# A change to a kernel

A Trainium2 kernel in Tile. Each change is traced through the code before it is run; then its result is given, and at the end why.

## The inputs

From the reference program:

~~~python
D_MODEL = 1024
BATCH = 1
SEQ = 512
DEPTH = 1
D_FF = 2816
NORM_EPS = 1e-6
SSD_HEAD_DIM = 64
SSD_HEADS = D_MODEL // SSD_HEAD_DIM
SSD_WIDTH = SSD_HEADS * SSD_HEAD_DIM
SSD_GROUPS = 2
SSD_STATE = 128
SSD_CONV = 4
SSD_CHUNK = 128
ATT_QK_DIM = 64
ATT_V_DIM = 2 * ATT_QK_DIM
ATT_HEADS = D_MODEL // ATT_V_DIM
ATT_WIDTH = ATT_HEADS * ATT_V_DIM
ATT_BLOCK = 128
MIX_WIDTH = SSD_WIDTH + ATT_WIDTH
CONV_CH = SSD_WIDTH + 2 * SSD_GROUPS * SSD_STATE
QK_WIDTH = ATT_HEADS * 2 * ATT_QK_DIM
IN_SIZES = (SSD_WIDTH, CONV_CH, SSD_HEADS, QK_WIDTH, QK_WIDTH, ATT_WIDTH)
IN_WIDTH = SSD_WIDTH + CONV_CH + SSD_HEADS + 2 * QK_WIDTH + ATT_WIDTH
kernel_name = "hymba_ssd_diffattn_macaron"
_drawn_inputs = setup_inputs
def setup_inputs(seed: int = 0) -> dict:
    key = jax.random.key(seed)
    ks = jax.random.split(key, 24)
    f32 = jnp.float32
    def nrm(k, shape, scale):
        return jax.random.normal(k, shape, f32) * scale
    def gain(k, shape):
        return 1.0 + 0.02 * jax.random.normal(k, shape, f32)
    dt0 = jnp.exp(jax.random.uniform(ks[9], (DEPTH, SSD_HEADS), f32, math.log(1e-3), math.log(1e-1)))
    dt_bias = dt0 + jnp.log(-jnp.expm1(-dt0))
    return {
        "x": jax.random.normal(ks[0], (BATCH, SEQ, D_MODEL), f32),
        "ffn1_norm_w": gain(ks[1], (DEPTH, D_MODEL)),
        "ffn1_w_gate": nrm(ks[2], (DEPTH, D_MODEL, D_FF), D_MODEL ** -0.5),
        "ffn1_w_up": nrm(ks[3], (DEPTH, D_MODEL, D_FF), D_MODEL ** -0.5),
        "ffn1_w_down": nrm(ks[4], (DEPTH, D_FF, D_MODEL), D_FF ** -0.5),
        "mix_norm_w": gain(ks[5], (DEPTH, D_MODEL)),
        "w_in": nrm(ks[6], (DEPTH, D_MODEL, IN_WIDTH), D_MODEL ** -0.5),
        "conv_w": nrm(ks[7], (DEPTH, SSD_CONV, CONV_CH), SSD_CONV ** -0.5),
        "conv_b": nrm(ks[8], (DEPTH, CONV_CH), 0.02),
        "dt_bias": dt_bias,
        "a_log": jnp.log(jax.random.uniform(ks[10], (DEPTH, SSD_HEADS), f32, 1.0, 16.0)),
        "d_skip": gain(ks[11], (DEPTH, SSD_HEADS)),
        "ssd_norm_w": gain(ks[12], (DEPTH, SSD_WIDTH)),
        "q_norm_w": gain(ks[13], (DEPTH, ATT_QK_DIM)),
        "k_norm_w": gain(ks[14], (DEPTH, ATT_QK_DIM)),
        "lambda_q1": nrm(ks[15], (DEPTH, ATT_QK_DIM), 0.1),
        "lambda_k1": nrm(ks[16], (DEPTH, ATT_QK_DIM), 0.1),
        "lambda_q2": nrm(ks[17], (DEPTH, ATT_QK_DIM), 0.1),
        "lambda_k2": nrm(ks[18], (DEPTH, ATT_QK_DIM), 0.1),
        "attn_subln_w": gain(ks[19], (DEPTH, ATT_V_DIM)),
        "w_out": nrm(ks[20], (DEPTH, MIX_WIDTH, D_MODEL), MIX_WIDTH ** -0.5),
        "ffn2_norm_w": gain(ks[21], (DEPTH, D_MODEL)),
        "ffn2_w_gate": nrm(ks[22], (DEPTH, D_MODEL, D_FF), D_MODEL ** -0.5),
        "ffn2_w_up": nrm(ks[23], (DEPTH, D_MODEL, D_FF), D_MODEL ** -0.5),
        "ffn2_w_down": nrm(jax.random.fold_in(key, 99), (DEPTH, D_FF, D_MODEL), D_FF ** -0.5),
    }
def setup_inputs(seed=0):
    import zlib
    import numpy as np
    out = dict(_drawn_inputs(seed))
    spreads = {}
    factors = {'ffn1_norm_w': 4.838,
     'conv_b': 3.971,
     'd_skip': 6.116,
     'ssd_norm_w': 5.592,
     'q_norm_w': 6.53,
     'k_norm_w': 6.83,
     'lambda_k1': 3.233,
     'lambda_k2': 5.079,
     'attn_subln_w': 6.822,
     'ffn2_norm_w': 8.0}
    for name, (base, spread) in spreads.items():
        noise = np.random.default_rng([zlib.crc32(name.encode()), seed]).standard_normal(out[name].shape)
        drawn = base * np.exp(spread * noise) if base else spread * noise
        out[name] = __import__('jax').numpy.asarray(drawn.astype(out[name].dtype))
    for name, factor in factors.items():
        out[name] = (out[name] * factor).astype(out[name].dtype)
    return out
~~~

## The kernel

This version passes the check below. Parts that the changes do not touch are left out, as marked.

~~~python
from contextlib import ExitStack
import concourse.bass as bass
import concourse.tile as tile
from concourse import mybir
from concourse.masks import make_identity
from concourse._compat import with_exitstack
F32 = mybir.dt.float32
F32R = mybir.dt.float32r
BF16 = mybir.dt.bfloat16
I32 = mybir.dt.int32
AF = mybir.ActivationFunctionType
ALU = mybir.AluOpType
AX = mybir.AxisListType.X
PSUM = bass.MemoryType.PSUM
DRAM = bass.MemoryType.DRAM
P = 128
T = 512
NB = T // P
KD = 8
NF = 22
EPS = 1e-6
PARTS1 = (6, 6, 6, 4)
PARTS2 = (4, 6, 6, 6)
LAMBDA_INIT = 0.2
EARLY1, EARLY2 = 0, 2
WARM = 11
C_N1, C_NM, C_N2, C_CW, C_CB, C_SUB = 0, 8, 16, 24, 72, 84
NCOL = 85
R_DTB, R_AL, R_DS, R_SN, R_QW, R_KW, R_LQ1, R_LK1, R_LQ2, R_LK2 = (
    0, 16, 32, 48, 1072, 1136, 1200, 1264, 1328, 1392)
NROW = 1456
@with_exitstack
def hymba_layer(ctx: ExitStack, tc: tile.TileContext, xT, gu1, dn1, wxbc, wdt, wz, wv, wqk,
                wo, gu2, dn2, cols, rows, out):
    nc = tc.nc
    V, S, G, PE = nc.vector, nc.scalar, nc.gpsimd, nc.tensor
    const = ctx.enter_context(tc.tile_pool(name="const", bufs=1))
    wpool = ctx.enter_context(tc.tile_pool(name="wpool", bufs=4))
    dram = ctx.enter_context(tc.tile_pool(name="dram", bufs=1, space=DRAM))
    pspool = ctx.enter_context(tc.tile_pool(name="psum", bufs=8, space=PSUM))
    def pM(name, dt=F32):
        return pspool.tile([P, T], dt, tag="P", name=name)
# ... lines 43 to 59 left out
    def ffn_pieces(gu, dn, parts, early):
        lst = []
        for kind, a, b in ffn_plan(parts, early):
            if kind == "std":
                lst.append(("plain", gu[a, b], 1024))
            elif kind == "seven":
                lst.append(("seven", gu[a, b], gu[a + 1, b]))
            else:
                f, n = sum(parts[:a]), parts[a]
                lst.append(("plain", dn[b, :, f * P:(f + n) * P], n * P))
        return lst
# ... lines 71 to 84 left out
    pool_hi = [False]
    def load_raw(src, n):
        raw = wpool.tile([P, 1024], F32, tag="raw", name="raw", bufs=3)
        nc.sync.dma_start(raw[:, :n], src)
        return raw
    def split_part(raw, hi, lo, a, b):
        if pool_hi[0]:
            G.tensor_scalar(hi[:, a:b], raw[:, a:b], 1.0, 1.0, op0=ALU.mult, op1=ALU.mult)
        else:
            S.copy(hi[:, a:b], raw[:, a:b])
        V.tensor_sub(lo[:, a:b], raw[:, a:b], hi[:, a:b].bitcast(F32))
    def hi_lo():
        return wpool.tile([P, 1024], F32R, tag="whi", name="whi"), wpool.tile([P, 1024], F32R, tag="wlo", name="wlo")
    def split_w(raw, n):
        hi, lo = hi_lo()
        split_part(raw, hi, lo, 0, n)
        return hi, lo
    def prep(upto):
        while len(ready) < min(upto, len(pieces)):
            i = len(ready)
            if pieces[i][0] == "plain":
                _, src, n = pieces[i]
                ready.append(split_w(load_raw(src, n), n))
                continue
            r1, r2 = load_raw(pieces[i][1], 1024), load_raw(pieces[i][2], 1024)
            b11, b21, b12, b22 = r1[:, :512], r1[:, 512:], r2[:, :512], r2[:, 512:]
            n = scratch["n"]
            t = scratch["t"][:, n % 2] if n > 1 else scratch["hp"].tile([P, 2048], F32, tag="hp", name="tw0")
            scratch["n"] += 1
            t1, t3, t2, t4 = (t[:, q * 512:(q + 1) * 512] for q in range(4))
            V.tensor_sub(t1, b12, b11)
            V.tensor_sub(t3, b22, b12)
            V.tensor_sub(t2, b22, t1)
            V.tensor_sub(t4, t2, b21)
            ready.append([split_w(r1, 1024), split_w(t[:, :1024], 1024), split_w(t[:, 1024:], 1024),
                          split_w(b22, 512)])
    def piece(ahead=2):
        i = taken[0]
        taken[0] += 1
        prep(i + 1 + ahead)
        return ready[i]
    def blk(w, k, width=P):
        return w[:, k * width:(k + 1) * width]
    def mm3(ps, w, k, xh, xl, start, stop):
        hi, lo = blk(w[0], k), blk(w[1], k)
        PE.matmul(ps, lhsT=hi, rhs=xh, start=start, stop=False)
        PE.matmul(ps, lhsT=hi, rhs=xl, start=False, stop=False)
        PE.matmul(ps, lhsT=lo, rhs=xh, start=False, stop=stop)
    xpool_cm = tc.tile_pool(name="x1", bufs=1, side="right")
    xpool = xpool_cm.__enter__()
    x1 = [xpool.tile([P, T], F32, name=f"x1_{d}") for d in range(KD)]
    zeros = const.tile([P, T], BF16, name="zeros")
# ... lines 137 to 139 left out
        PE.matmul(warm, lhsT=zeros[:, :P], rhs=zeros, start=i == 0, stop=i == WARM - 1)
    col = const.tile([P, NCOL], F32, name="col")
    ident = const.tile([P, P], F32, name="ident")
    make_identity(nc, ident)
    identr = const.tile([P, P], F32R, name="identr")
    S.copy(identr, ident)
    identb = const.tile([P, P], BF16, name="identb")
    V.tensor_copy(identb, ident)
    ones = const.tile([P, P], F32, name="ones")
    G.memset(ones, 1.0)
    triu = const.tile([P, P], F32, name="triu")
    G.memset(triu, 1.0)
    G.affine_select(triu, triu, pattern=[[1, P]], compare_op=ALU.is_ge, fill=0.0, base=0,
                    channel_multiplier=-1)
    cmask = const.tile([P, P], BF16, name="cmask")
    G.memset(cmask, 0.0)
    G.affine_select(cmask, cmask, pattern=[[-1, P]], compare_op=ALU.is_ge, fill=-1e30, base=0,
                    channel_multiplier=1)
    epst = const.tile([P, 1], F32, name="epst")
    G.memset(epst, EPS)
    tiny = ctx.enter_context(tc.tile_pool(name="tiny", bufs=2))
    xn_cm = tc.tile_pool(name="xn", bufs=1)
    xnpool = xn_cm.__enter__()
    def rsqrt(dst, v, shape, tag):
        y = tiny.tile(shape, F32, tag=f"rs_y{tag}", name="rs_y")
        t = tiny.tile(shape, F32, tag=f"rs_t{tag}", name="rs_t")
        ti = t.bitcast(I32)
        V.tensor_scalar(ti, v.bitcast(I32), 1, None, op0=ALU.arith_shift_right)
        V.tensor_scalar(y.bitcast(I32), ti, -1, 0x5F3759DF, op0=ALU.mult, op1=ALU.add)
        for it in range(3):
            V.tensor_mul(t, y, y)
            V.scalar_tensor_tensor(t, t, -0.5, v, op0=ALU.mult, op1=ALU.mult)
            V.scalar_tensor_tensor(dst if it == 2 else y, t, 1.5, y, op0=ALU.add, op1=ALU.mult)
    class Normed:
        def __init__(self, pool, sqp, wcol, name):
            self.sqp, self.pool = sqp, pool
            self.xh = pool.tile([P, KD, T], F32R, tag="xnh", name=f"xh{name}")
            self.xl = pool.tile([P, KD, T], F32R, tag="xnl", name=f"xl{name}")
            self.wcol, self.name = wcol, name
            self.acc = const.tile([P, T], F32, tag="nacc", name=f"acc{name}")
            self.rbc = const.tile([P, T], F32, tag="rbc", name=f"rbc{name}")
        def add(self, d, x):
            self.split(d, x)
            self.square(d, x)
        def split(self, d, x):
            w = col[:, self.wcol + d:self.wcol + d + 1]
            S.activation(self.xh[:, d, :], x, AF.Copy, scale=w)
            V.scalar_tensor_tensor(self.xl[:, d, :], x, w, self.xh[:, d, :].bitcast(F32),
                                   op0=ALU.mult, op1=ALU.subtract)
        def square(self, d, x):
            if d == 0:
                S.activation(self.acc, x, AF.Square)
            else:
                first = self.name == "1"
                sq = pP("sq") if first else self.sqp.tile([P, T], F32, tag="sq", name="sq", bufs=1)
                S.activation(sq, x, AF.Square)
                (V if first else G).tensor_add(self.acc, sq, self.acc)
        def finish(self):
# ... lines 198 to 200 left out
            self.v = tiny.tile([P, NB], F32, tag="nv", name=f"v{self.name}")
            V.tensor_scalar(self.v, ps[:, :NB], 1.0 / 1024, EPS, op0=ALU.mult, op1=ALU.add)
            self.r = tiny.tile([P, NB], F32, tag="nr", name=f"r{self.name}")
# ... lines 204 to 216 left out
    pool_hi[0] = True
    for i in range(2):
        first.append(wpool.tile([P, 1024], F32, tag="raw", name="raw", bufs=3))
# ... lines 220 to 229 left out
    pool_hi[0] = False
    prep(4)
    def ffn(xn, x, done, name, parts, early):
        sp_cm = tc.tile_pool(name=f"str{name}", bufs=1)
        hp_cm = tc.tile_pool(name=f"ffn{name}", bufs=5)
        sp, hp = sp_cm.__enter__(), hp_cm.__enter__()
        ah = sp.tile([P, 4, 7, 256], F32R, name=f"ah{name}")
        al = sp.tile([P, 4, 7, 256], F32R, name=f"al{name}")
        def operands(i):
            tx = hp.tile([P, 8, 256], F32, tag="hp", name="tx")
            for k, at in ((i, 6), (i + 4, 0)):
                c = xn.wcol + k
                V.scalar_tensor_tensor(tx[:, at:at + 2, :].rearrange("p a b -> p (a b)"), x[k], col[:, c:c + 1],
                                       xn.rbc, op0=ALU.mult, op1=ALU.mult)
            V.tensor_add(tx[:, 2], tx[:, 7], tx[:, 1])
            V.tensor_sub(tx[:, 3], tx[:, 2], tx[:, 6])
            V.tensor_sub(tx[:, 4], tx[:, 6], tx[:, 7])
            V.tensor_sub(tx[:, 5], tx[:, 0], tx[:, 3])
            S.copy(ah[:, i], tx[:, 0:7])
            V.tensor_sub(al[:, i], tx[:, 0:7], ah[:, i].bitcast(F32))
        def h_pair(g, u):
            h = hp.tile([P, 2, 2, T], F32R, tag="hp", name="h")
            S.activation(g, g, AF.Silu)
            V.tensor_mul(u, u, g)
            S.copy(h[:, 0], u)
            V.tensor_sub(h[:, 1], u, h[:, 0].bitcast(F32))
            return h
        def product(ps, a, w, off):
            for i in range(4):
                hi, lo = (z[:, off + i * P:off + (i + 1) * P] for z in w)
                PE.matmul(ps, lhsT=hi, rhs=ah[:, i, a], start=i == 0, stop=False)
                PE.matmul(ps, lhsT=hi, rhs=al[:, i, a], start=False, stop=False)
                PE.matmul(ps, lhsT=lo, rhs=ah[:, i, a], start=False, stop=i == 3)
# ... lines 263 to 284 left out
        def down(pi, d):
            n = parts[pi]
            w = piece()
            ps = pP(f"dn{name}_{pi}_{d}")
            for k in range(n):
                h = hs[pi][k // 2]
                mm3(ps, w, k, h[:, 0, k % 2], h[:, 1, k % 2], k == 0, k == n - 1)
            V.scalar_tensor_tensor(x[d], ps, 0.5, x[d], op0=ALU.mult, op1=ALU.add)
            if pi == len(parts) - 1:
                done(d)
        def std(f, g):
# ... lines 296 to 312 left out
            if f % 2 and g:
                gu0 = hp.tile([P, 2, 2, T], F32, tag="hp", name="gu0")
# ... lines 315 to 318 left out
        scratch["t"] = xn.pool.tile([P, 2, 2048], F32, tag="xnh", name=f"tw{name}")
        scratch["n"], scratch["hp"] = 0, hp
        tmp = xn.pool.tile([P, 4, 1024], F32, tag="xnl", name=f"cw{name}")
# ... lines 322 to 337 left out
    xsave = dram.tile([KD, P, T], F32, name="xsave")
    nm = [None]
    def done1(d):
        if d == 0:
            nm[0] = Normed(xnpool, xpool, C_NM, "m")
        nm[0].add(d, x1[d])
        G.dma_start(xsave[d], x1[d])
    ffn(n1, x1, done1, "1", PARTS1, EARLY1)
    nm = nm[0]
    xpool_cm.__exit__(None, None, None)
    mix_cm = tc.tile_pool(name="mix", bufs=1)
    mix = mix_cm.__enter__()
    row = mix.tile([P, NROW], F32, name="row")
    nc.sync.dma_start(row, rows.partition_broadcast(P))
    vhl = [[mix.tile([P, NB, 256], F32R, tag=f"v{z}{g}", name=f"v{z}{g}") for z in "hl"] for g in range(4)]
    lam = const.tile([P, 1], F32, name="lam")
    wqk_row = const.tile([P, P], F32, name="wqk_row")
    arow = const.tile([P, 16], F32, name="arow")
    def small_consts():
        pr = tiny.tile([P, 2, 64], F32, tag="lamp", name="lamp")
        V.tensor_mul(pr[:, 0, :], row[:, R_LQ1:R_LQ1 + 64], row[:, R_LK1:R_LK1 + 64])
        V.tensor_mul(pr[:, 1, :], row[:, R_LQ2:R_LQ2 + 64], row[:, R_LK2:R_LK2 + 64])
        sm = tiny.tile([P, 2], F32, tag="lams", name="lams")
        V.tensor_reduce(sm, pr, axis=AX, op=ALU.add)
        S.activation(sm, sm, AF.Exp)
        V.tensor_sub(lam, sm[:, 0:1], sm[:, 1:2])
        V.tensor_scalar(lam, lam, LAMBDA_INIT, None, op0=ALU.add)
        for t in range(2):
            V.scalar_tensor_tensor(wqk_row[:, t * 64:(t + 1) * 64], row[:, R_QW:R_QW + 64], 0.125,
                                   row[:, R_KW:R_KW + 64], op0=ALU.mult, op1=ALU.mult)
        S.activation(arow, row[:, R_AL:R_AL + 16], AF.Exp)
        V.tensor_scalar(arow, arow, -1.0, None, op0=ALU.mult)
    ssd_cm = tc.tile_pool(name="ssd", bufs=1)
    ssd = ssd_cm.__enter__()
    xs = ssd.tile([P, NB, 1024], F32, name="xs")
    sz = ssd.tile([P, NB, 1024], F32, name="sz")
    bT = ssd.tile([P, 2, T], F32, name="bT")
    cT = ssd.tile([P, 2, T], F32, name="cT")
    btok = ssd.tile([P, NB, 2, P], F32, name="btok")
    dts = ssd.tile([P, NB, 16], F32, name="dts")
    acs = ssd.tile([P, NB, 16], F32, name="acs")
    ea = ssd.tile([P, NB, 16], F32, name="ea")
    dsd = ssd.tile([P, NB, 16], F32, name="dsd")
    cdec = ssd.tile([P, NB, 16], F32, name="cdec")
    acs_d = dram.tile([64, P], F32, name="acs_d")
    ysave = dram.tile([P, KD, NB, P], F32, name="ysave")
    cv_cm = tc.tile_pool(name="conv", bufs=2)
    cv = cv_cm.__enter__()
    def conv_tile(t, ps):
        u = cv.tile([P, T + 3], F32, tag="u", name="u")
        G.memset(u[:, 0:3], 0.0)
        V.tensor_mul(u[:, 3:], ps, nm.rbc)
        a = cv.tile([P, T], F32, tag="a", name="a")
        def cw(i):
            c = C_CW + t * 4 + i
            return col[:, c:c + 1]
# ... lines 394 to 398 left out
        else:
            dst = cv.tile([P, T], F32, tag="xst", name="xst")
        S.activation(dst, a, AF.Silu)
        return dst
    def conv_tr(t, dst):
        if t < 10:
            pt = pM(f"xt{t}")
            for j in range(NB):
                PE.transpose(blk(pt, j), dst[:, j * P:(j + 1) * P], ident)
            o = xs[:, :, t * P:(t + 1) * P] if t < 8 else btok[:, :, t - 8, :]
            S.copy(o, pt.rearrange("p (a b) -> p a b", a=NB))
    def dt_proj():
        w = piece()
        ws = cv.tile([P, KD, 48], F32R, tag="dtw", name="dtw", bufs=1)
# ... lines 413 to 415 left out
        ps = pM("psdt")
# ... lines 417 to 422 left out
        raw = cv.tile([48, T], F32, tag="dtr", name="dtr", bufs=1)
        S.copy(raw, ps[:48, :])
        pt = pM("psdtT")
# ... lines 426 to 428 left out
    def dt_finish(pt):
        sh = [P, NB, 16]
        def tt(name):
            return tiny.tile(sh, F32, tag=name, name=name, bufs=1)
        x = tt("dtx")
        pv = pt[:, :192].rearrange("p (a b) -> p a b", a=NB)
        S.copy(x, pv[:, :, 32:48])
        V.tensor_tensor(x, pv[:, :, 0:16], x, op=ALU.add)
        V.tensor_tensor(x, x, nm.r.unsqueeze(2).to_broadcast(sh), op=ALU.mult)
# ... lines 438 to 440 left out
        S.activation(u, u, AF.Exp, scale=-1.0)
        s = tt("dt_s")
        V.tensor_scalar(s, u, 2.0, None, op0=ALU.add)
# ... lines 444 to 451 left out
        V.scalar_tensor_tensor(p, p, 2.0, s, op0=ALU.add, op1=ALU.mult)
        V.scalar_tensor_tensor(dts, x, 0.0, p, op0=ALU.max, op1=ALU.add)
# ... lines 454 to 466 left out
        at = cv.tile([64, P], F32, tag="acsT", name="acsT", bufs=1)
# ... lines 468 to 475 left out
        ps = [pP(f"xbc{n}{i}") for i in range(2)]
# ... lines 477 to 494 left out
        for t, dst in pend:
# ... lines 496 to 500 left out
    hr = const.tile([P, NB], F32, name="hr")
    V.tensor_scalar(hr, nm.r, 0.5, None, op0=ALU.mult)
    e2 = const.tile([P, NB], F32, name="e2")
    V.tensor_scalar(e2, nm.v, EPS, None, op0=ALU.mult)
    def tok_proj(name, cb, ahead=2):
        ws = [piece(ahead), piece(ahead)]
        for half in range(2):
            ps = pJ(f"{name}_{half}")
            psv = ps.rearrange("p (b c) -> p b c", c=256)
            for jj in range(2):
                j = half * 2 + jj
                o = psv[:, jj, :]
                for k in range(KD):
                    w = ws[k // 4]
                    hi, lo = blk(w[0], k % 4, 256), blk(w[1], k % 4, 256)
                    xh, xl = nm.xh[:, k, j * P:(j + 1) * P], nm.xl[:, k, j * P:(j + 1) * P]
                    PE.matmul(o, lhsT=xh, rhs=hi, start=k == 0, stop=False)
                    PE.matmul(o, lhsT=xh, rhs=lo, start=False, stop=False)
                    PE.matmul(o, lhsT=xl, rhs=hi, start=False, stop=k == KD - 1)
                if jj == 1:
                    cb(half, psv)
                yield
    state = ssd.tile([P, 2, T], F32, name="state")
    sview = lambda a: a.rearrange("p (a b) -> p a b", b=64)
    def z_group(g):
        def cb(half, ps):
            for jj in range(2):
                j = half * 2 + jj
                zr = sz[:, j, g * 256:(g + 1) * 256]
                th = sb.tile([P, 256], F32, tag="th", name="th")
                S.activation(th, ps[:, jj, :], AF.Tanh, scale=hr[:, j:j + 1])
                S.activation(zr, ps[:, jj, :], AF.Copy, scale=hr[:, j:j + 1])
                V.scalar_tensor_tensor(zr, th, 1.0, zr, op0=ALU.add, op1=ALU.mult)
        return tok_proj(f"z{g}", cb)
    def v_group(g):
        def cb(half, ps):
            for jj in range(2):
                j = half * 2 + jj
                h, lo = (z[:, j, :] for z in vhl[g])
                S.activation(h, ps[:, jj, :], AF.Copy, scale=nm.r[:, j:j + 1])
                V.scalar_tensor_tensor(lo, ps[:, jj, :], nm.r[:, j:j + 1],
                                       h.bitcast(F32), op0=ALU.mult, op1=ALU.subtract)
        return tok_proj(f"v{g}", cb)
    ssq = [ssd.tile([P, NB], F32, name=f"ssq{g}") for g in range(2)]
    def ssd_a(c, g):
        hs = slice(g * 8, g * 8 + 8)
        sh = [P, 8, 64]
        cs = slice(c * P, (c + 1) * P)
        ab = sb.tile([P, 8, P], F32, tag="ab", name="ab", bufs=3)
        nc.sync.dma_start(ab, acs_d[c * 16 + g * 8:c * 16 + g * 8 + 8, :].partition_broadcast(P))
        pcb = pM(f"cb{c}{g}")
        PE.matmul(pcb[:, :P], lhsT=bT[:, g, cs], rhs=cT[:, g, cs], start=True, stop=True)
        cbm = sb.tile([P, P], F32, tag="cbm", name="cbm")
        V.tensor_mul(cbm, pcb[:, :P], triu)
        for h in range(8):
            S.activation(ab[:, h, :], ab[:, h, :], AF.Relu, bias=acs[:, c, g * 8 + h:g * 8 + h + 1], scale=-1.0)
        S.activation(ab, ab, AF.Exp, scale=-1.0)
        xg = sview(xs[:, c, g * 512:(g + 1) * 512])
        xdt = sb.tile(sh, F32, tag="xdt", name="xdt")
        V.tensor_tensor(xdt, xg, dts[:, c, hs].unsqueeze(2).to_broadcast(sh), op=ALU.mult)
        V.tensor_tensor(ab, ab, cbm.unsqueeze(1).to_broadcast([P, 8, P]), op=ALU.mult)
        xdd = None
        if c < NB - 1:
            xdd = sb.tile(sh, F32, tag="xdd", name="xdd", bufs=1)
            V.tensor_tensor(xdd, xdt, dsd[:, c, hs].unsqueeze(2).to_broadcast(sh), op=ALU.mult)
        y = sb.tile(sh, F32, tag="y", name="y")
        for h in range(8):
            S.activation(y[:, h, :], xg[:, h, :], AF.Copy, scale=row[:, R_DS + g * 8 + h:R_DS + g * 8 + h + 1])
        return ab, xdt, xdd, y
    pds = {}
    def ssd_o(c, g, m, xdt, xdd, y):
# ... lines 572 to 575 left out
        if c > 0:
            PE.matmul(pd[1], lhsT=cT[:, g, cs], rhs=state[:, g, :], start=True, stop=True)
            yo = sb.tile(sh, F32, tag="yo", name="yo", bufs=1)
# ... lines 579 to 589 left out
    def ssd_d(c, g, m, xdt, xdd, y):
        pd = pds.pop((c, g))
        for h in range(8):
            PE.matmul(pd[0][:, h * 64:(h + 1) * 64], lhsT=m[:, h, :], rhs=xdt[:, h, :], start=True, stop=True)
        V.tensor_tensor(y, sview(pd[0]), y, op=ALU.add)
        zt = sview(sz[:, c, g * 512:(g + 1) * 512])
        V.tensor_mul(zt, zt, y)
        S.activation(y, zt, AF.Square, accum_out=ssq[g][:, c:c + 1])
    def ssd_n(g):
        ss = tiny.tile([P, NB], F32, tag="ss", name=f"ss{g}")
        V.tensor_scalar(ss, ssq[g], 1.0 / 512, EPS, op0=ALU.mult, op1=ALU.add)
        rr = tiny.tile([P, NB], F32, tag="ssr", name="ssr")
        rsqrt(rr, ss, [P, NB], "s")
        sl = slice(g * 512, (g + 1) * 512)
        for c in range(NB):
            V.scalar_tensor_tensor(sz[:, c, sl], sz[:, c, sl], rr[:, c:c + 1], row[:, R_SN + g * 512:R_SN + (g + 1) * 512],
                                   op0=ALU.mult, op1=ALU.mult)
    def ssd_c(c, g):
        yt = sb.tile([P, 4, P], F32, tag="yt", name="yt")
        pt = pM(f"yt{c}{g}")
        for i in range(4):
            PE.transpose(blk(pt, i), sz[:, c, g * 512 + i * P:g * 512 + (i + 1) * P], ident)
        S.copy(yt.rearrange("p a b -> p (a b)"), pt)
        nc.sync.dma_start(ysave[:, g * 4:g * 4 + 4, c, :], yt)
    steps = [(c, g) for g in range(2) for c in range(NB)]
    units = [z_group(0), z_group(1), v_group(0), z_group(2), z_group(3), v_group(1), v_group(2), v_group(3)]
    def unit(n=1):
        while n and units:
            try:
                next(units[0])
                n -= 1
            except StopIteration:
                units.pop(0)
    unit()
    for t, dst in last_conv:
        conv_tr(t, dst)
    cv_cm.__exit__(None, None, None)
    sb_cm = tc.tile_pool(name="ssdb", bufs=2)
# ... lines 628 to 631 left out
    for n, s in enumerate(steps):
# ... lines 633 to 640 left out
        if n in (5, 6):
            for c in (0, 1) if n == 5 else (2, 3):
                ssd_c(c, 0)
        unit()
    unit(32)
    def last_ssd():
        for c in range(NB):
            ssd_c(c, 1)
    def rsqrt_act(dst, v, shape):
        y = tiny.tile(shape, F32, tag="ra_y", name="ra_y")
        t = tiny.tile(shape, F32, tag="ra_t", name="ra_t")
        S.activation(y, v, AF.Ln)
        S.activation(y, y, AF.Exp, scale=-0.5)
        V.tensor_mul(t, y, y)
        V.scalar_tensor_tensor(t, t, -0.5, v, op0=ALU.mult, op1=ALU.mult)
        V.scalar_tensor_tensor(dst, t, 1.5, y, op0=ALU.add, op1=ALU.mult)
    sub = const.tile([P, 1], F32, name="sub")
    V.tensor_scalar(sub, col[:, C_SUB:C_SUB + 1], 1.0 - LAMBDA_INIT, None, op0=ALU.mult)
    def qk_half(h, half, ps):
        sq = at.tile([P, 2, 256], F32, tag="sq", name="sqk")
        S.activation(sq, ps, AF.Square)
        ss = tiny.tile([P, 2, 4], F32, tag="qss", name="qss")
        V.tensor_reduce(ss, sq.rearrange("p a (b c) -> p a b c", c=64), axis=AX, op=ALU.add)
        V.scalar_tensor_tensor(ss, ss, 1.0 / 64, e2[:, 2 * half:2 * half + 2].unsqueeze(2).to_broadcast([P, 2, 4]),
                               op0=ALU.mult, op1=ALU.add)
        rs = tiny.tile([P, 2, 4], F32, tag="qrs", name="qrs", bufs=6)
        rsqrt_act(rs, ss, [P, 2, 4])
        qf = at.tile([P, 2, P], F32, tag="qf", name="qf")
        V.tensor_tensor(qf, ps[:, :, 0:P], wqk_row.unsqueeze(1).to_broadcast([P, 2, P]), op=ALU.mult)
        kf = at.tile([P, 2, 2, 64], F32, tag="kf", name="kf")
        V.tensor_tensor(kf, ps[:, :, P:].rearrange("p a (b c) -> p a b c", c=64),
                        rs[:, :, 2:4].unsqueeze(3).to_broadcast([P, 2, 2, 64]), op=ALU.mult)
        qf = qf.rearrange("p a (b c) -> p (a b) c", c=64)
        kf = kf.rearrange("p a b c -> p (a b) c")
        qs = at.tile([P, 4, 2, 64], F32R, tag="qs", name="qs", bufs=3)
        kh = at.tile([P, 4, 2, 64], F32R, tag="kh", name="kh", bufs=3)
        kl = at.tile([P, 4, 2, 64], F32R, tag="kl", name="kl", bufs=3)
        S.copy(qs[:, :, 0, :], qf)
        G.tensor_sub(qs[:, :, 1, :], qf, qs[:, :, 0, :].bitcast(F32))
        kd = kf.unsqueeze(2).to_broadcast([P, 4, 2, 64])
        S.copy(kh, kd)
        G.tensor_tensor(kl, kd, kh.bitcast(F32), op=ALU.subtract)
        qk[h].append((rs, qs, kh, kl))
    qk = {}
    def qk_proj(h):
        qk[h] = []
        return tok_proj(f"qk{h}", lambda half, ps: qk_half(h, half, ps), 0 if h else 2)
    qkT = {}
    def qk_tr(h):
        res = []
        for t in range(2):
            for si, tag in enumerate(("qT", "khT", "klT")):
                pt = pM(f"{tag}{h}{t}", F32R)
                for j in range(NB):
                    s = qk[h][j // 2][1 + si]
                    PE.transpose(blk(pt, j), s[:, (j % 2) * 2 + t].rearrange("p a b -> p (a b)"), identr)
                d = at.tile([P, T], F32R, tag=f"{tag}{t}", name=tag)
                if si == 2:
                    V.tensor_copy(d, pt.bitcast(F32))
                else:
                    S.copy(d, pt.bitcast(F32))
                res.append(d)
        qkT[h] = res
    sm = {}
    def att_s(h, i):
        K = (i + 1) * P
        kc = max(K, 256)
        if i < 2:
            ps2 = pM(f"sc{h}{i}").rearrange("p (a b) -> p a b", a=2)
            ps = [ps2[:, t] for t in range(2)]
        else:
            ps = [pM(f"sc{h}{i}{t}") for t in range(2)]
        for t in range(2):
            qT, khT, klT = qkT[h][3 * t:3 * t + 3]
            PE.matmul(ps[t][:, :kc], lhsT=blk(qT, i), rhs=khT[:, :kc], start=True, stop=False)
            PE.matmul(ps[t][:, :kc], lhsT=blk(qT, i), rhs=klT[:, :kc], start=False, stop=False)
            PE.matmul(ps[t][:, i * P:K], lhsT=identb, rhs=cmask, start=False, stop=True)
        rs = qk[h][i // 2][0][:, i % 2, :]
        nmx = tiny.tile([P, 2], F32, tag="nmx", name="nmx")
        if i < 2:
            V.tensor_reduce(nmx, ps2[:, :, :K], axis=AX, op=ALU.max, negate=True)
        else:
            for t in range(2):
                V.tensor_reduce(nmx[:, t:t + 1], ps[t][:, :K], axis=AX, op=ALU.max, negate=True)
        V.tensor_mul(nmx, nmx, rs[:, 0:2])
        pe = at.tile([P, 2, T], F32, tag="pe", name="pe", bufs=3)
        l = tiny.tile([P, 2], F32, tag="l", name="l")
        for t in range(2):
            S.activation(pe[:, t, :K], ps[t][:, :K], AF.Exp, bias=nmx[:, t:t + 1], scale=rs[:, t:t + 1],
                         accum_out=l[:, t:t + 1])
        V.reciprocal(l, l)
        V.scalar_tensor_tensor(l[:, 1:2], l[:, 1:2], -1.0, lam, op0=ALU.mult, op1=ALU.mult)
        G.tensor_scalar(pe[:, 0, :K], pe[:, 0, :K], l[:, 0:1], 1.0, op0=ALU.mult, op1=ALU.mult)
        V.scalar_tensor_tensor(pe[:, 0, :K], pe[:, 1, :K], l[:, 1:2], pe[:, 0, :K], op0=ALU.mult, op1=ALU.add)
        sm[h, i] = pe
    def att_t(h, i):
        K = (i + 1) * P
        pe = sm[h, i]
        pt = pM(f"at{h}{i}")
        for kb in range(i + 1):
            PE.transpose(blk(pt, kb), pe[:, 0, kb * P:(kb + 1) * P], ident)
        pv = pt[:, :K].rearrange("p (a b) -> p a b", b=P)
        dh = atH[:, 0:i + 1, i * P:(i + 1) * P]
        S.copy(dh, pv)
        V.tensor_tensor(atL[:, 0:i + 1, i * P:(i + 1) * P], pv, dh.bitcast(F32), op=ALU.subtract)
    osqs = {}
    def att_av(h):
        po = pM(f"o{h}")
        vh, vl = (z[:, :, h % 2 * P:(h % 2 + 1) * P] for z in vhl[h // 2])
        for kb in range(NB):
            n0 = min(kb * P, 256)
            st = dict(lhsT=vh[:, kb, :])
            PE.matmul(po[:, n0:], rhs=atH[:, kb, n0:], start=kb == 0, stop=False, **st)
            PE.matmul(po[:, n0:], rhs=atL[:, kb, n0:], start=False, stop=False, **st)
            PE.matmul(po[:, n0:], lhsT=vl[:, kb, :], rhs=atH[:, kb, n0:], start=False,
                      stop=kb == NB - 1)
        osq = at.tile([P, T], F32, tag="osq", name="osq")
        S.activation(osq, po, AF.Square)
        S.activation(oT[:, h, :], po, AF.Copy, scale=sub[:, 0:1])
        osqs[h] = osq
    def att_n(h):
        osq = osqs[h]
        pm = pM(f"om{h}")
        PE.matmul(pm, lhsT=ones, rhs=osq, start=True, stop=True)
        y0 = osq
        v = at.tile([P, T], F32, tag="ov", name="ov")
        S.activation(v, pm, AF.Identity, scale=1.0 / 128, bias=epst)
        S.activation(y0, v, AF.Ln)
        S.activation(y0, y0, AF.Exp, scale=-0.5)
        o = oT[:, h, :]
        G.tensor_mul(o, o, y0)
        S.activation(y0, y0, AF.Square)
        G.tensor_mul(v, v, y0)
        G.tensor_scalar(v, v, -0.5, 1.5, op0=ALU.mult, op1=ALU.add)
        G.tensor_mul(o, o, v)
    yhl = []
    def y_split():
        yh = xnpool.tile([P, KD, T], F32R, tag="xnh", name="yh")
        yl = xnpool.tile([P, KD, T], F32R, tag="xnl", name="yl")
        for t in range(0, KD, 2):
            yt = wpool.tile([P, 1024], F32, tag="raw", name="yt", bufs=3)
            nc.sync.dma_start(yt, ysave[:, t:t + 2].rearrange("p a b c -> p (a b c)"))
            h = yh[:, t:t + 2, :].rearrange("p a b -> p (a b)")
            G.tensor_scalar(h, yt, 1.0, 1.0, op0=ALU.mult, op1=ALU.mult)
            V.tensor_sub(yl[:, t:t + 2, :].rearrange("p a b -> p (a b)"), yt, h.bitcast(F32))
        yhl.extend((yh, yl))
    wo_ps = {}
    ohl = {}
    def o_split(h):
        g = h // 2
        if g not in ohl:
            ohl[g] = [mix.tile([P, 2, T], F32R, tag=f"v{z}{g}", name=f"o{z}{g}") for z in "hl"]
        oh, ol = (z[:, h % 2, :] for z in ohl[g])
        S.copy(oh, oT[:, h, :])
        V.tensor_sub(ol, oT[:, h, :], oh.bitcast(F32))
    def y_part(d):
        w = piece()
        for k in range(KD):
            mm3(wo_ps[d], w, k, yhl[0][:, k, :], yhl[1][:, k, :], k == 0, False)
            if k == 3:
                yield
        yield
    def o_part(d, k0, k1):
        w = piece()
        for k in range(k0, k1):
            oh, ol = (z[:, k % 2, :] for z in ohl[k // 2])
            mm3(wo_ps[d], w, k - k0, oh, ol, False, k == KD - 1)
        yield
    def wo_fill(d):
        return [y_part(d), y_part(d + 1), o_part(d, 0, 4), o_part(d + 1, 0, 4)]
    fillers = []
    def fill():
        while fillers:
            try:
                next(fillers[0])
                return
            except StopIteration:
                fillers.pop(0)
    f0 = qk_proj(0)
    next(f0)
    last_ssd()
    sb_cm.__exit__(None, None, None)
    ssd_cm.__exit__(None, None, None)
    at_cm = tc.tile_pool(name="att", bufs=1)
    at = at_cm.__enter__()
    tc.keep_in_program_order(S.preload_act_table_set("natural_log_exp_and_others"))
    oT = at.tile([P, KD, T], F32, tag="oT", name="oT")
    atH = at.tile([P, NB, T], F32R, name="atH")
    atL = at.tile([P, NB, T], F32R, name="atL")
    G.memset(atH[:, 3, 256:384].bitcast(F32), 0.0)
    G.memset(atL[:, 3, 256:384].bitcast(F32), 0.0)
    for _ in f0:
        pass
    fillers += [qk_proj(h) for h in range(1, 8)]
    fill()
    fill()
    pool_hi[0] = True
    for h in range(8):
        qk_tr(h)
        fill()
        if h > 0:
            att_t(h - 1, 2)
            att_t(h - 1, 3)
        att_s(h, 0)
        att_s(h, 1)
        if h > 0:
            att_av(h - 1)
            if h % 2 == 0:
                o_split(h - 2)
        prep(taken[0] + 1)
        fill()
        if h == 6:
            pool_hi[0] = False
# ... lines 854 to 856 left out
        att_t(h, 0)
        att_s(h, 2)
        if h > 0:
            att_n(h - 1)
            if h % 2 == 0:
                o_split(h - 1)
        prep(taken[0] + 2)
        fill()
        att_t(h, 1)
        att_s(h, 3)
        if h == 7:
            wo_ps[2], wo_ps[3] = pM("wo2"), pM("wo3")
            fillers += wo_fill(2)
        fill()
    fill()
    att_t(7, 2)
    fill()
    att_t(7, 3)
    fill()
    att_av(7)
    o_split(6)
    fill()
    wo_ps[4], wo_ps[5] = pJ("wo4"), pJ("wo5")
    fillers += wo_fill(4)
    att_n(7)
    while fillers:
        fill()
    o_split(7)
    at_cm.__exit__(None, None, None)
    x2pool = ctx.enter_context(tc.tile_pool(name="x2", bufs=1, side="right"))
    x2 = [x2pool.tile([P, T], F32, name=f"x2_{d}") for d in range(KD)]
# ... lines 888 to 890 left out
    def wo_done(d):
        V.tensor_tensor(x2[d], wo_ps[d], x2[d], op=ALU.add)
        n2.add(d, x2[d])
    for d in range(6):
# ... lines 895 to 905 left out
    def done2(d):
        nc.sync.dma_start(out[d], x2[d])
    ffn(n2, x2, done2, "2", PARTS2, EARLY2)
def kernel(**inputs):
# ... lines 910 to 913 left out
    def c(v):
        return np.ascontiguousarray(v)
    arrays = {}
    arrays["xT"] = c(a["x"][0].T.reshape(KD, P, T))
    def stat(w):
        k, n = w.shape[0] // P, w.shape[1] // P
        return c(w.reshape(k, P, n, P).transpose(2, 1, 0, 3))
    def ffn(i):
        g, u, d = (a[f"ffn{i}_w_{s}"][0] for s in ("gate", "up", "down"))
        gu = c(np.stack([stat(g), stat(u)], 1).reshape(NF, 2, P, 1024))
        return gu, stat(d).reshape(KD, P, NF * P)
# ... lines 925 to 929 left out
    def mov(m):
        g = m.shape[1] // 256
        return c(m.reshape(2, 4, P, g, 256).transpose(3, 0, 2, 1, 4).reshape(g, 2, P, 1024))
# ... lines 933 to 937 left out
    def cl(v):
        return v.reshape(-1, P).T
# ... lines 940 to 947 left out
    args = [nc.dram_tensor(f"in_{n}", v.shape, mybir.dt.from_np(v.dtype), kind="ExternalInput").ap()
            for n, v in arrays.items()]
    args.append(nc.dram_tensor("out_x", (KD, P, T), F32, kind="ExternalOutput").ap())
# ... lines 951 to 956 left out
~~~

## The check

Each version is built for the chip and then run in the instruction-level simulator with its race detector on. The run must end, and the outputs must be finite and agree with the reference within bounds. A version can fail by a data race, a semaphore race, a deadlock, NaN or inf, wrong values, a read of memory that it has not written, or a refusal by the build. The simulator fills memory that was never written with NaN and refuses most reads of bytes that still belong to an earlier tile. Tile gives a tile its slot at its first write; tiles of one tag take their slots in the order in which the code first writes them, while other ready work may be reordered; a deadlock over slots is found when the kernel is built. The race detector takes semaphore waits and drains, with what follows from them, as order. Queue order serves between TensorE's matmuls and transposes, except in the row-tile case below; on another engine it does not order a compute instruction's write after an earlier compute instruction's read, whatever the distance. It also counts as data races, when nothing orders them, two engines on one PSUM bank and 32-partition quadrant, reads included; two matmuls from different row tiles of one tiling mode into one bank and quadrant; and two Pool instructions in which different Q7 cores both read or both write the same 16 partitions, the cores being counted from each operand's start partition. A wait on an engine's compute instruction covers its earlier compute instructions. Most reads of SBUF or PSUM bytes last written under another tensor's name are refused, padding included.

## Change 1, to the kernel above

~~~diff
--- before.py
+++ after.py
@@ -349,8 +349,9 @@
     mix = mix_cm.__enter__()
     row = mix.tile([P, NROW], F32, name="row")
     nc.sync.dma_start(row, rows.partition_broadcast(P))
-    vhl = [[mix.tile([P, NB, 256], F32R, tag=f"v{z}{g}", name=f"v{z}{g}") for z in "hl"] for g in range(4)]
+    vt = [mix.tile([P, NB, 256], F32, tag=f"v{g}", name=f"v{g}") for g in range(4)]
     lam = const.tile([P, 1], F32, name="lam")
+    nlam = const.tile([P, 1], F32, name="nlam")
     wqk_row = const.tile([P, P], F32, name="wqk_row")
     arow = const.tile([P, 16], F32, name="arow")
     def small_consts():
@@ -361,7 +362,7 @@
         V.tensor_reduce(sm, pr, axis=AX, op=ALU.add)
         S.activation(sm, sm, AF.Exp)
         V.tensor_sub(lam, sm[:, 0:1], sm[:, 1:2])
-        V.tensor_scalar(lam, lam, LAMBDA_INIT, None, op0=ALU.add)
+        V.tensor_scalar(nlam, lam, -1.0, -LAMBDA_INIT, op0=ALU.mult, op1=ALU.add)
         for t in range(2):
             V.scalar_tensor_tensor(wqk_row[:, t * 64:(t + 1) * 64], row[:, R_QW:R_QW + 64], 0.125,
                                    row[:, R_KW:R_KW + 64], op0=ALU.mult, op1=ALU.mult)
@@ -536,10 +537,7 @@
         def cb(half, ps):
             for jj in range(2):
                 j = half * 2 + jj
-                h, lo = (z[:, j, :] for z in vhl[g])
-                S.activation(h, ps[:, jj, :], AF.Copy, scale=nm.r[:, j:j + 1])
-                V.scalar_tensor_tensor(lo, ps[:, jj, :], nm.r[:, j:j + 1],
-                                       h.bitcast(F32), op0=ALU.mult, op1=ALU.subtract)
+                S.activation(vt[g][:, j, :], ps[:, jj, :], AF.Copy, scale=nm.r[:, j:j + 1])
         return tok_proj(f"v{g}", cb)
     ssq = [ssd.tile([P, NB], F32, name=f"ssq{g}") for g in range(2)]
     def ssd_a(c, g):
@@ -646,9 +644,9 @@
     def last_ssd():
         for c in range(NB):
             ssd_c(c, 1)
-    def rsqrt_act(dst, v, shape):
-        y = tiny.tile(shape, F32, tag="ra_y", name="ra_y")
-        t = tiny.tile(shape, F32, tag="ra_t", name="ra_t")
+    def rsqrt_act(dst, v, shape, tag=""):
+        y = tiny.tile(shape, F32, tag=f"ra_y{tag}", name="ra_y")
+        t = tiny.tile(shape, F32, tag=f"ra_t{tag}", name="ra_t")
         S.activation(y, v, AF.Ln)
         S.activation(y, y, AF.Exp, scale=-0.5)
         V.tensor_mul(t, y, y)
@@ -665,22 +663,12 @@
                                op0=ALU.mult, op1=ALU.add)
         rs = tiny.tile([P, 2, 4], F32, tag="qrs", name="qrs", bufs=6)
         rsqrt_act(rs, ss, [P, 2, 4])
-        qf = at.tile([P, 2, P], F32, tag="qf", name="qf")
+        qf = at.tile([P, 2, P], F32, tag="qf", name="qf", bufs=4)
         V.tensor_tensor(qf, ps[:, :, 0:P], wqk_row.unsqueeze(1).to_broadcast([P, 2, P]), op=ALU.mult)
-        kf = at.tile([P, 2, 2, 64], F32, tag="kf", name="kf")
-        V.tensor_tensor(kf, ps[:, :, P:].rearrange("p a (b c) -> p a b c", c=64),
+        kf = at.tile([P, 2, P], F32, tag="kf", name="kf", bufs=4)
+        V.tensor_tensor(kf.rearrange("p a (b c) -> p a b c", c=64), ps[:, :, P:].rearrange("p a (b c) -> p a b c", c=64),
                         rs[:, :, 2:4].unsqueeze(3).to_broadcast([P, 2, 2, 64]), op=ALU.mult)
-        qf = qf.rearrange("p a (b c) -> p (a b) c", c=64)
-        kf = kf.rearrange("p a b c -> p (a b) c")
-        qs = at.tile([P, 4, 2, 64], F32R, tag="qs", name="qs", bufs=3)
-        kh = at.tile([P, 4, 2, 64], F32R, tag="kh", name="kh", bufs=3)
-        kl = at.tile([P, 4, 2, 64], F32R, tag="kl", name="kl", bufs=3)
-        S.copy(qs[:, :, 0, :], qf)
-        G.tensor_sub(qs[:, :, 1, :], qf, qs[:, :, 0, :].bitcast(F32))
-        kd = kf.unsqueeze(2).to_broadcast([P, 4, 2, 64])
-        S.copy(kh, kd)
-        G.tensor_tensor(kl, kd, kh.bitcast(F32), op=ALU.subtract)
-        qk[h].append((rs, qs, kh, kl))
+        qk[h].append((rs, qf, kf))
     qk = {}
     def qk_proj(h):
         qk[h] = []
@@ -688,91 +676,81 @@
     qkT = {}
     def qk_tr(h):
         res = []
-        for t in range(2):
-            for si, tag in enumerate(("qT", "khT", "klT")):
-                pt = pM(f"{tag}{h}{t}", F32R)
-                for j in range(NB):
-                    s = qk[h][j // 2][1 + si]
-                    PE.transpose(blk(pt, j), s[:, (j % 2) * 2 + t].rearrange("p a b -> p (a b)"), identr)
-                d = at.tile([P, T], F32R, tag=f"{tag}{t}", name=tag)
-                if si == 2:
-                    V.tensor_copy(d, pt.bitcast(F32))
-                else:
-                    S.copy(d, pt.bitcast(F32))
-                res.append(d)
+        for si, tag in enumerate(("qT", "kT")):
+            pt = pM(f"{tag}{h}")
+            for j in range(NB):
+                PE.transpose(blk(pt, j), qk[h][j // 2][1 + si][:, j % 2, :], ident)
+            d = at.tile([P, T], F32, tag=tag, name=tag, bufs=2)
+            S.copy(d, pt)
+            res.append(d)
         qkT[h] = res
-    sm = {}
+    ls, sm, aT = {}, {}, {}
     def att_s(h, i):
         K = (i + 1) * P
-        kc = max(K, 256)
-        if i < 2:
-            ps2 = pM(f"sc{h}{i}").rearrange("p (a b) -> p a b", a=2)
-            ps = [ps2[:, t] for t in range(2)]
-        else:
-            ps = [pM(f"sc{h}{i}{t}") for t in range(2)]
+        if i == 0:
+            ls[h] = tiny.tile([P, 2, NB], F32, tag="l", name="l", bufs=3)
+        ps = [pM(f"sc{h}{i}{t}") for t in range(2)]
+        qT, kT = qkT[h]
         for t in range(2):
-            qT, khT, klT = qkT[h][3 * t:3 * t + 3]
-            PE.matmul(ps[t][:, :kc], lhsT=blk(qT, i), rhs=khT[:, :kc], start=True, stop=False)
-            PE.matmul(ps[t][:, :kc], lhsT=blk(qT, i), rhs=klT[:, :kc], start=False, stop=False)
+            r = slice(t * 64, t * 64 + 64)
+            PE.matmul(ps[t][:, :K], lhsT=qT[r, i * P:K], rhs=kT[r, :K], start=True, stop=False)
+        for t in range(2):
             PE.matmul(ps[t][:, i * P:K], lhsT=identb, rhs=cmask, start=False, stop=True)
         rs = qk[h][i // 2][0][:, i % 2, :]
         nmx = tiny.tile([P, 2], F32, tag="nmx", name="nmx")
-        if i < 2:
-            V.tensor_reduce(nmx, ps2[:, :, :K], axis=AX, op=ALU.max, negate=True)
-        else:
-            for t in range(2):
-                V.tensor_reduce(nmx[:, t:t + 1], ps[t][:, :K], axis=AX, op=ALU.max, negate=True)
+        for t in range(2):
+            V.tensor_reduce(nmx[:, t:t + 1], ps[t][:, :K], axis=AX, op=ALU.max, negate=True)
         V.tensor_mul(nmx, nmx, rs[:, 0:2])
-        pe = at.tile([P, 2, T], F32, tag="pe", name="pe", bufs=3)
-        l = tiny.tile([P, 2], F32, tag="l", name="l")
+        pe = at.tile([P, 2, K], F32, tag=f"pe{i}", name="pe", bufs=2)
+        l = ls[h][:, :, i]
         for t in range(2):
-            S.activation(pe[:, t, :K], ps[t][:, :K], AF.Exp, bias=nmx[:, t:t + 1], scale=rs[:, t:t + 1],
+            S.activation(pe[:, t], ps[t][:, :K], AF.Exp, bias=nmx[:, t:t + 1], scale=rs[:, t:t + 1],
                          accum_out=l[:, t:t + 1])
-        V.reciprocal(l, l)
-        V.scalar_tensor_tensor(l[:, 1:2], l[:, 1:2], -1.0, lam, op0=ALU.mult, op1=ALU.mult)
-        G.tensor_scalar(pe[:, 0, :K], pe[:, 0, :K], l[:, 0:1], 1.0, op0=ALU.mult, op1=ALU.mult)
-        V.scalar_tensor_tensor(pe[:, 0, :K], pe[:, 1, :K], l[:, 1:2], pe[:, 0, :K], op0=ALU.mult, op1=ALU.add)
+        c = tiny.tile([P, 1], F32, tag="lc", name="lc")
+        V.reciprocal(c, l[:, 1:2])
+        V.scalar_tensor_tensor(c, l[:, 0:1], nlam[:, 0:1], c, op0=ALU.mult, op1=ALU.mult)
+        V.scalar_tensor_tensor(pe[:, 0], pe[:, 1], c[:, 0:1], pe[:, 0], op0=ALU.mult, op1=ALU.add)
         sm[h, i] = pe
     def att_t(h, i):
         K = (i + 1) * P
-        pe = sm[h, i]
+        pe = sm.pop((h, i))
         pt = pM(f"at{h}{i}")
         for kb in range(i + 1):
             PE.transpose(blk(pt, kb), pe[:, 0, kb * P:(kb + 1) * P], ident)
-        pv = pt[:, :K].rearrange("p (a b) -> p a b", b=P)
-        dh = atH[:, 0:i + 1, i * P:(i + 1) * P]
-        S.copy(dh, pv)
-        V.tensor_tensor(atL[:, 0:i + 1, i * P:(i + 1) * P], pv, dh.bitcast(F32), op=ALU.subtract)
-    osqs = {}
+        aT[h, i] = at.tile([P, K], F32, tag=f"aT{i}", name="aT", bufs=2)
+        S.copy(aT[h, i], pt[:, :K])
+    ons = {}
     def att_av(h):
         po = pM(f"o{h}")
-        vh, vl = (z[:, :, h % 2 * P:(h % 2 + 1) * P] for z in vhl[h // 2])
-        for kb in range(NB):
-            n0 = min(kb * P, 256)
-            st = dict(lhsT=vh[:, kb, :])
-            PE.matmul(po[:, n0:], rhs=atH[:, kb, n0:], start=kb == 0, stop=False, **st)
-            PE.matmul(po[:, n0:], rhs=atL[:, kb, n0:], start=False, stop=False, **st)
-            PE.matmul(po[:, n0:], lhsT=vl[:, kb, :], rhs=atH[:, kb, n0:], start=False,
-                      stop=kb == NB - 1)
-        osq = at.tile([P, T], F32, tag="osq", name="osq")
-        S.activation(osq, po, AF.Square)
-        S.activation(oT[:, h, :], po, AF.Copy, scale=sub[:, 0:1])
-        osqs[h] = osq
-    def att_n(h):
-        osq = osqs[h]
-        pm = pM(f"om{h}")
-        PE.matmul(pm, lhsT=ones, rhs=osq, start=True, stop=True)
-        y0 = osq
-        v = at.tile([P, T], F32, tag="ov", name="ov")
-        S.activation(v, pm, AF.Identity, scale=1.0 / 128, bias=epst)
-        S.activation(y0, v, AF.Ln)
-        S.activation(y0, y0, AF.Exp, scale=-0.5)
-        o = oT[:, h, :]
-        G.tensor_mul(o, o, y0)
-        S.activation(y0, y0, AF.Square)
-        G.tensor_mul(v, v, y0)
-        G.tensor_scalar(v, v, -0.5, 1.5, op0=ALU.mult, op1=ALU.add)
-        G.tensor_mul(o, o, v)
+        for i in range(NB):
+            a = aT.pop((h, i))
+            for kb in range(i + 1):
+                PE.matmul(blk(po, i), lhsT=blk(a, kb), rhs=vt[h // 2][:, kb, h % 2 * P:(h % 2 + 1) * P],
+                          start=kb == 0, stop=kb == i)
+        oss = tiny.tile([P, NB], F32, tag="oss", name="oss")
+        junk = at.tile([P, P], F32, tag="junk", name="junk")
+        for i in range(NB):
+            S.activation(junk, blk(po, i), AF.Square, accum_out=oss[:, i:i + 1])
+        ov = tiny.tile([P, NB], F32, tag="ov", name="ov")
+        l0 = ls[h][:, 0, :]
+        V.scalar_tensor_tensor(ov, l0, EPS, l0, op0=ALU.mult, op1=ALU.mult)
+        V.scalar_tensor_tensor(ov, oss, 1.0 / 128, ov, op0=ALU.mult, op1=ALU.add)
+        orr = tiny.tile([P, NB], F32, tag="orr", name="orr")
+        rsqrt_act(orr, ov, [P, NB], "o")
+        on = ons[h] = at.tile([P, NB, P], F32, tag="on", name="on", bufs=2)
+        V.tensor_tensor(on, po.rearrange("p (a b) -> p a b", a=NB), orr.unsqueeze(2).to_broadcast([P, NB, P]), op=ALU.mult)
+    ohl = {}
+    def att_o(h):
+        g = h // 2
+        if g not in ohl:
+            ohl[g] = [mix.tile([P, 2, T], F32R, tag=f"{z}{g}", name=f"o{z}{g}") for z in ("v", "ol")]
+        pt = pM(f"oT{h}")
+        on = ons.pop(h)
+        for i in range(NB):
+            PE.transpose(blk(pt, i), on[:, i, :], ident)
+        oh, ol = (z[:, h % 2, :] for z in ohl[g])
+        S.activation(oh, pt, AF.Copy, scale=sub[:, 0:1])
+        V.scalar_tensor_tensor(ol, pt, sub[:, 0:1], oh.bitcast(F32), op0=ALU.mult, op1=ALU.subtract)
     yhl = []
     def y_split():
         yh = xnpool.tile([P, KD, T], F32R, tag="xnh", name="yh")
@@ -781,18 +759,10 @@
             yt = wpool.tile([P, 1024], F32, tag="raw", name="yt", bufs=3)
             nc.sync.dma_start(yt, ysave[:, t:t + 2].rearrange("p a b c -> p (a b c)"))
             h = yh[:, t:t + 2, :].rearrange("p a b -> p (a b)")
-            G.tensor_scalar(h, yt, 1.0, 1.0, op0=ALU.mult, op1=ALU.mult)
+            S.copy(h, yt)
             V.tensor_sub(yl[:, t:t + 2, :].rearrange("p a b -> p (a b)"), yt, h.bitcast(F32))
         yhl.extend((yh, yl))
     wo_ps = {}
-    ohl = {}
-    def o_split(h):
-        g = h // 2
-        if g not in ohl:
-            ohl[g] = [mix.tile([P, 2, T], F32R, tag=f"v{z}{g}", name=f"o{z}{g}") for z in "hl"]
-        oh, ol = (z[:, h % 2, :] for z in ohl[g])
-        S.copy(oh, oT[:, h, :])
-        V.tensor_sub(ol, oT[:, h, :], oh.bitcast(F32))
     def y_part(d):
         w = piece()
         for k in range(KD):
@@ -824,17 +794,11 @@
     at_cm = tc.tile_pool(name="att", bufs=1)
     at = at_cm.__enter__()
     tc.keep_in_program_order(S.preload_act_table_set("natural_log_exp_and_others"))
-    oT = at.tile([P, KD, T], F32, tag="oT", name="oT")
-    atH = at.tile([P, NB, T], F32R, name="atH")
-    atL = at.tile([P, NB, T], F32R, name="atL")
-    G.memset(atH[:, 3, 256:384].bitcast(F32), 0.0)
-    G.memset(atL[:, 3, 256:384].bitcast(F32), 0.0)
     for _ in f0:
         pass
     fillers += [qk_proj(h) for h in range(1, 8)]
     fill()
     fill()
-    pool_hi[0] = True
     for h in range(8):
         qk_tr(h)
         fill()
@@ -843,26 +807,21 @@
             att_t(h - 1, 3)
         att_s(h, 0)
         att_s(h, 1)
-        if h > 0:
-            att_av(h - 1)
-            if h % 2 == 0:
-                o_split(h - 2)
         prep(taken[0] + 1)
         fill()
         if h == 6:
-            pool_hi[0] = False
             y_split()
             wo_ps[0], wo_ps[1] = pJ("wo0"), pJ("wo1")
             fillers += wo_fill(0)
-        att_t(h, 0)
+        if h > 0:
+            att_av(h - 1)
         att_s(h, 2)
-        if h > 0:
-            att_n(h - 1)
-            if h % 2 == 0:
-                o_split(h - 1)
         prep(taken[0] + 2)
         fill()
+        att_t(h, 0)
         att_t(h, 1)
+        if h > 1:
+            att_o(h - 2)
         att_s(h, 3)
         if h == 7:
             wo_ps[2], wo_ps[3] = pM("wo2"), pM("wo3")
@@ -874,14 +833,16 @@
     att_t(7, 3)
     fill()
     att_av(7)
-    o_split(6)
+    att_o(6)
     fill()
     wo_ps[4], wo_ps[5] = pJ("wo4"), pJ("wo5")
     fillers += wo_fill(4)
-    att_n(7)
+    fill()
+    fill()
+    fill()
+    att_o(7)
     while fillers:
         fill()
-    o_split(7)
     at_cm.__exit__(None, None, None)
     x2pool = ctx.enter_context(tc.tile_pool(name="x2", bufs=1, side="right"))
     x2 = [x2pool.tile([P, T], F32, name=f"x2_{d}") for d in range(KD)]
~~~

### Trace

1. Hunks in order.
- `vhl` (8 F32R tiles) becomes `vt`, 4 F32 tiles [128,4,256], tags `v0..v3` in `mix` (bufs 1).
- New `nlam`; `lam` loses its `+0.2`.
- `v_group` writes `vt[g]` once.
- `rsqrt_act` gains a tag suffix.
- `qk_half` keeps `qf`, `kf` [128,2,128] with bufs 4; `qs/kh/kl` go.
- `qk_tr` makes two fp32 transposed tiles `qT`, `kT` with bufs 2.
- `att_s`: two PSUM tiles for every i, 64-row matmuls, `ls` (tag `l`, bufs 3), `pe{i}`, `lc`.
- `att_t` writes `aT{i}`; `att_av` is token-major with `oss`, `junk`, `ov`, `orr`, `on`.
- `att_o` replaces `att_n` and `o_split`, with tags `v{g}` and `ol{g}`.
- `y_split` moves its copy from GpSimd to ScalarE.
- `oT`, `atH`, `atL`, their memsets and the `pool_hi` switch go; the head loop and tail are reordered.

2. Is the score layout right? `qf[:, j%2, :]` holds columns `t*64+c`, as the old rearrange `(a b) c` with `c=64` shows. The transpose puts them on partitions `t*64+c`, and block j on tokens `j*128..`. For t=1, i=2: `lhsT=qT[64:128, 256:384]`, `rhs=kT[64:128, :384]`, output [128,384]. Both operands start at partition 64, a legal row position. For i=3 the output is 512 fp32, one bank. This is the full q·k of sub-head t.

3. Do row tiles collide in PSUM? The Trainium skill, "PSUM — Partial Sum Buffer", warns that TensorE writes from different row tiles into one bank and quadrant collide. Rows 0:64 write `ps[0]` and rows 64:128 write `ps[1]`. `ps = [pM(f"sc{h}{i}{t}") for t in range(2)]` now applies to i=0 and 1 too, so the shared `ps2` bank is gone and each row tile has its own live tile. The `identb`/`cmask` matmul then writes the same bank with all 128 rows, a different tiling mode, so it is not two row tiles of one mode. The Trainium skill, "TensorE: Matmul & The Clock Gate", states that matmuls start and end in program order. A bank passes to a new tile only after the ScalarE `Exp` that read it, which itself waited on TensorE.

4. Written-bits. In `att_s`, `start=True` on `ps[1]` clears another bank, so the mask adds onto columns `i*128:K` of `ps[0]`, whose bits are set. In `att_av` four groups share `po`: i=0 is one matmul, i=1 has kb 0,1, i=3 has kb 0..3. Each group ends before the next `start=kb == 0`. That start clears bits and leaves data, so finished blocks survive, and all 512 columns are written before `po.rearrange(...)` is read.

5. Arithmetic. `nlam = -lam - 0.2`, the negative of the old `lam`. `c = (l0*nlam)*(1/l1)`, so `pe[:,0] = e0 - λ(l0/l1)e1 = l0·(e0/l0 - λe1/l1)`. `po` is therefore `l0·o` per token, with tokens on partitions, since `lhsT=blk(a, kb)` is [key, query] and `rhs` is [key, channel]. `ov = mean(po²) + EPS·l0²` equals `l0²(mean(o²)+EPS)`, so `po·orr` is the normalised o. After the max shift, l0 and l1 lie in [1,512]: the reciprocal and `Ln` see positive finite input. `att_o` transposes channels onto partitions, where `sub[:, 0:1]` applies as before. `ls[h][:, 0, :]` is written for i=0..3 in iteration h and read in h+1, and is no longer inverted in place.

6. Does tag `v{g}` deadlock? `oh` of group g needs the single slot of `vt[g]`, whose last reader is `att_av(2g+1)`.
- g=0: `att_o(0)` runs at h=2, after `att_av(1)` in the same iteration.
- g=1: h=4, after `att_av(3)`. g=2: h=6, after `att_av(5)`.
- g=3: tail order is `att_av(7)`, then `att_o(6)`.
Each release precedes the first write in code order. Both tiles are 4096 bytes per partition.

7. Rotating SBUF tags. `tok_proj` yields 4 times; two fills precede the loop and four run per head, so head h's projection ends at fill 4h, in iteration h-1.
- `qf`/`kf`: before `qk_tr(0)` the live set is h0 halves 0,1 and h1 half 0, three of 4 slots. Before `qk_tr(1)` it is again three.
- `on`: at h, `att_av(h-1)` writes while `on[h-2]` waits for `att_o(h-2)`, two of 2. In the tail `on[5]` was consumed at h=7, so `on[7]` joins `on[6]` only.
- `aT{i}`: (h-1,0),(h-1,1) come from iteration h-1, (h-1,2),(h-1,3) from the head of h, all before `att_av(h-1)`; `att_t(h,0)` follows it. For h=7 the tail writes i=2,3 before `att_av(7)`.
- `pe{2}`, `pe{3}` of h-1 are transposed before `att_s(h, 2)`. `ls` has two of 3 live.

8. Fillers against `ohl`. Fill 28 is the second fill of h=6, which ends `qk7` before `y_split` claims `xnh`. `wo_fill(0)` takes six fills, with `o_part(0,0,4)` at the third fill of h=7. It reads heads 0..3, last written by `att_o(3)` at h=5. The tail runs y2, y2, y3, y3, then o2, o3, y4, then `att_o(7)`; all printed `o_part` calls stop at head 3. The part for heads 4..7 lies in lines left out after `wo_done`, which follow `att_o(7)`.

9. PSUM slots. `pM` uses tag `P` with 8 slots; `pJ` and `pP` are left out. Counting them in the same 8: mid-loop one projection tile is held across fills, and each `att_s` pair has readers that need no later tile. At `att_s(7,3)` `wo0`, `wo1` and two score tiles make four. At `att_o(7)` at most six `wo` tiles plus `oT7` make seven. No slot waits on later code.

10. Engines sharing a bank. In `att_o` the VectorE op on `pt` reads `oh`, so it waits on the ScalarE read. In `att_av` the VectorE read of `po` needs `orr`, which follows all four `Square` reads through `oss`. Each VectorE op has one PSUM input, and no GpSimd op touches PSUM. The four writes to `junk` are one tile's tracked overwrites. The removed memsets served only `atH/atL[:, 3, 256:384]`; `aT{i}` has exactly K columns, all copied from `pt[:, :K]`.

11. Space in KiB per partition. `att` was 2+1+1+18+12+12+2+2+16+16 = 82. It is now 2+4+4+8+20+10+0.5+4 = 52.5. The value tiles in `mix` stay at 8×4 = 32.

12. No fault follows from the printed lines. The riskiest new access is the pair of 64-row fp32 matmuls issued back to back, followed by the full-row mask matmul. The line `ps = [pM(f"sc{h}{i}{t}") for t in range(2)]` closes it by giving each row tile its own bank. Next is the reuse of tag `v{g}`, closed by `att_av(h - 1)` standing before `att_o(h - 2)`. The version is expected to pass.

Verdict before the run: it passes the check (chance of passing: 80 in 100).

### Result

The version passed the check.

## Why change 1 passed

A near version failed with a data race:

~~~text
PsumBankConflict: PSUM bank conflict (core 0): PE WRITE(sc00_5870) and the earlier PE WRITE(sc00_5870) both use PSUM bank 0, partitions 0-31, and nothing orders them: the earlier instruction is PE instruction #3604 and engine PE is only synchronized with PE instructions through #3584. PSUM collision: two Tensor Engine matmuls from different row tiles (stationary operands at SBUF partitions 0 and 64, tiling mode 64x128) write the same PSUM bank quadrant (partitions 0-127 and 0-127) without ordering. The PE array runs different row tiles of one tiling mode concurrently; on trn2 this is NRT error 1004 (PSUM_COLLISION) at 4 or more fp32 columns per matmul and silently wrong sums at 1-2 columns.
[cut]
~~~

From that version to this one:

~~~diff
--- before.py
+++ after.py
@@ -690,21 +690,15 @@
         if i == 0:
             ls[h] = tiny.tile([P, 2, NB], F32, tag="l", name="l", bufs=3)
-        if i < 2:
-            ps2 = pM(f"sc{h}{i}").rearrange("p (a b) -> p a b", a=2)
-            ps = [ps2[:, t] for t in range(2)]
-        else:
-            ps = [pM(f"sc{h}{i}{t}") for t in range(2)]
+        ps = [pM(f"sc{h}{i}{t}") for t in range(2)]
         qT, kT = qkT[h]
         for t in range(2):
             r = slice(t * 64, t * 64 + 64)
             PE.matmul(ps[t][:, :K], lhsT=qT[r, i * P:K], rhs=kT[r, :K], start=True, stop=False)
+        for t in range(2):
             PE.matmul(ps[t][:, i * P:K], lhsT=identb, rhs=cmask, start=False, stop=True)
         rs = qk[h][i // 2][0][:, i % 2, :]
         nmx = tiny.tile([P, 2], F32, tag="nmx", name="nmx")
-        if i < 2:
-            V.tensor_reduce(nmx, ps2[:, :, :K], axis=AX, op=ALU.max, negate=True)
-        else:
-            for t in range(2):
-                V.tensor_reduce(nmx[:, t:t + 1], ps[t][:, :K], axis=AX, op=ALU.max, negate=True)
+        for t in range(2):
+            V.tensor_reduce(nmx[:, t:t + 1], ps[t][:, :K], axis=AX, op=ALU.max, negate=True)
         V.tensor_mul(nmx, nmx, rs[:, 0:2])
         pe = at.tile([P, 2, K], F32, tag=f"pe{i}", name="pe", bufs=2)
~~~

The change holds at its riskiest place, the score matmuls in `att_s`. They now contract over 64 rows, `lhsT=qT[r, i * P:K]` with `r` starting at partition 0 or 64, so the two sub-heads are different row tiles. The rule comes from the Trainium skill, "PSUM — Partial Sum Buffer", and from the message: two row tiles of one tiling mode may not write one bank and quadrant unordered, and TensorE queue order does not separate them.

The near version kept `ps2 = pM(f"sc{h}{i}")` for `i < 2`, so both halves lay in one 2 KiB bank. The message names tile `sc00_5870`, bank 0, stationary operands at partitions 0 and 64, mode 64x128: head 0, block 0. The full-row mask matmul standing between the two did not count as order.

The original kernel shared `ps2` safely because `lhsT=blk(qT, i)` spanned all 128 rows. Here `ps = [pM(f"sc{h}{i}{t}") for t in range(2)]` gives each row tile its own bank for every `i`. That line removes the shared bank that the message names; the move of the mask matmuls was not run apart from it.

The shared groups in `po` also hold: each ends before the next `start=kb == 0`. The message reports error 1004 for such a collision on trn2; the simulator pass settles nothing about the chip.

The trace in hindsight. The forecast was right. Step 3 decided it, naming the per-`t` PSUM tiles as the guard against the row-tile collision that the near version met. The result settles, for the simulator, the argument of step 3 about the full-row mask matmul following a 64-row matmul into one bank; that the kernel was built shows that the `v{g}` slot reuse of step 6 and the slots of steps 7 and 9 do not deadlock. Step 9 rested on the assumption that the left-out `pJ` and `pP` share the 8 slots. Step 8 rested on left-out lines for heads 4 to 7. Step 11 did not form a total for the core.

To carry over. When a change narrows a matmul's contraction to slices that start at different partitions, check every PSUM tile that was packed with several outputs: two row tiles of one tiling mode may not write one bank and quadrant unordered. A bank of its own for each, as here, keeps them apart; TensorE queue order does not.
